# A change to a kernel

A Trainium2 kernel in Tile for eight cores. Each change is traced through the code before it is run; then its result is given, and at the end why.

## The inputs

From the reference program:

~~~python
D_MODEL = 1024
BATCH = 1
SEQ = 512
DEPTH = 2
GRID_W = 64
CTX_LEN = 256
HEAD_DIM = 64
GQA_Q_HEADS = 8
GQA_KV_HEADS = 2
GQA_GROUP = GQA_Q_HEADS // GQA_KV_HEADS
DIFF_HEADS = 4
DIFF_V_DIM = 2 * HEAD_DIM
CONV_CH = 512
CONV_WIDTH = 31
D_FF = -(-8 * D_MODEL // (3 * 256)) * 256
Q_BLOCK = 128
ROPE_THETA = 10000.0
EPS = 1e-6
ATTN_SCALE = HEAD_DIM ** -0.5
GQA_Q_W = GQA_Q_HEADS * HEAD_DIM
GQA_KV_W = GQA_KV_HEADS * HEAD_DIM
DIFF_QK_W = DIFF_HEADS * 2 * HEAD_DIM
DIFF_V_W = DIFF_HEADS * DIFF_V_DIM
CONV_IN_W = 2 * CONV_CH
IN_WIDTHS = (GQA_Q_W, GQA_KV_W, GQA_KV_W, DIFF_QK_W, DIFF_QK_W, DIFF_V_W, CONV_IN_W)
D_IN = sum(IN_WIDTHS)
IN_OFFSETS = tuple(int(v) for v in np.cumsum(IN_WIDTHS)[:-1])
N_BRANCH = 3
kernel_name = "hybrid_gqa_diffattn_conformer_prefix_dit"
~~~

The reference program's inputs, by name, type and shape, before any split over the cores:

~~~text
x: bfloat16 [1, 512, 1024]
c: bfloat16 [1, 1024]
ctx: bfloat16 [1, 256, 1024]
c_ctx: bfloat16 [1024]
w_mod: bfloat16 [2, 1024, 6144]
b_mod: bfloat16 [2, 6144]
g_norm1: bfloat16 [2, 1024]
w_in: bfloat16 [2, 1024, 3328]
w_gate: bfloat16 [2, 1024, 3072]
b_gate: bfloat16 [2, 3072]
g_q_gqa: bfloat16 [2, 64]
g_k_gqa: bfloat16 [2, 64]
g_q_diff: bfloat16 [2, 64]
g_k_diff: bfloat16 [2, 64]
lambda_q1: bfloat16 [2, 64]
lambda_k1: bfloat16 [2, 64]
lambda_q2: bfloat16 [2, 64]
lambda_k2: bfloat16 [2, 64]
g_subln: bfloat16 [2, 128]
w_dw: bfloat16 [2, 31, 512]
b_dw: bfloat16 [2, 512]
g_conv_ln: bfloat16 [2, 512]
b_conv_ln: bfloat16 [2, 512]
w_a: bfloat16 [2, 512, 1024]
w_b: bfloat16 [2, 512, 1024]
w_c: bfloat16 [2, 512, 1024]
w_out: bfloat16 [2, 1024, 1024]
g_norm2: bfloat16 [2, 1024]
w_ffn_in: bfloat16 [2, 1024, 5632]
w_ffn_out: bfloat16 [2, 2816, 1024]
~~~

## The kernel

This version passes the check below. Parts that the changes do not touch are left out, as marked.

~~~python
import math
import ml_dtypes
import numpy as np
from concourse import bass, mybir
AF = mybir.ActivationFunctionType
ALU = mybir.AluOpType
AX = mybir.AxisListType
BF = mybir.dt.bfloat16
F32 = mybir.dt.float32
I32 = mybir.dt.int32
FR = mybir.dt.float32r
G8 = [list(range(8))]
W8 = ("core_a", "core_b", "hbm")
EPS = 1e-6
D = 1024
NT = 768
CT = 256
FF = 2816
FS = 352
def input_shard_spec():
    return {
        "x": (None, None, W8),
# ... lines 23 to 35 left out
def _rope_table():
    t = np.arange(512)
    row, col = (t // 64).astype(np.float32), (t % 64).astype(np.float32)
    inv = (10000.0 ** (-np.arange(16, dtype=np.float32) / 16)).astype(np.float32)
    ang = np.stack([row[:, None] * inv, col[:, None] * inv], axis=1)
    c, s = np.cos(ang), np.sin(ang)
    cc = np.stack([c, c], axis=2).reshape(512, 64)
    ss = np.stack([-s, s], axis=2).reshape(512, 64)
    return np.concatenate([cc, ss], axis=1).astype(np.float32)
def kernel(tc, ins, outs):
    Kernel(tc, ins, outs).run()
class Kernel:
    def __init__(self, tc, ins, outs):
        self.tc, self.nc, self.ins, self.out = tc, tc.nc, ins, outs[0]
        self.cm = None
        self.recent = []
    def open_block(self, name, sems, bufs, skip=0):
        if self.cm is not None:
            self.cm.__exit__(None, None, None)
        self.r = {k: pool.tile(shape, dt, name=f"r_{name}_{k}", **kw) for k, (pool, shape, dt, kw) in bufs.items()}
        self.cm = self.tc.collective(
            replica_groups=G8, shared_outs=[t[:] for t in self.r.values()], sems=sems + skip, stream=name
        )
        self.cc = self.cm.__enter__()
        self.free = list(self.cc.sems)[skip:]
    def close_block(self):
        self.cm.__exit__(None, None, None)
        self.cm = None
    def send(self, *transfers):
        sem = self.free.pop(0)
        tot = 0
        for dst, src, pat, sizes in transfers:
            tot += self.cc.remote_dma_broadcast_einops(dst, src, remote_sem=sem, repeat=pat, sizes=sizes)
        self.cc.wait_inc(sem, tot, acquire=[t[0] for t in transfers])
    def load(self, out, in_, pace=None):
        nc = self.nc
        if pace is not None:
            if len(self.recent) >= pace:
                nc.sync.keepalive_nop([nc.sync.lower_ap(self.recent[-pace])])
            self.recent.append(out)
        nc.sync.dma_start(out=out, in_=in_)
    def fence(self, ap):
        self.nc.sync.keepalive_nop([self.nc.sync.lower_ap(ap)])
    def psA(self):
        return self.pA.tile([128, 2, 512], F32, name="psA", tag="A")
    def psS(self):
        return self.pS.tile([128, 512], F32, name="psS", tag="S")
    def psT(self):
        return self.pS.tile([128, 1024], BF, name="psT", tag="S")
    def warm(self, n):
        ps = self.psS()
        for _ in range(n):
            self.nc.tensor.matmul(ps[:], lhsT=self.idb[:], rhs=self.wsrc[:], start=True, stop=True)
    def rsqrt(self, v, n, eps):
        y = self.sb.tile([128, n], F32, name="rs_y", tag=f"rs_y{n}", bufs=3)
        x = self.sb.tile([128, n], F32, name="rs_x", tag=f"rs_x{n}", bufs=3)
        self.nc.gpsimd.tensor_scalar(out=x[:], in0=v, scalar1=eps, scalar2=None, op0=ALU.add)
        self.nc.gpsimd.tensor_tensor(out=y[:], in0=x[:], in1=self.mhalf[:, 0:n], op=ALU.pow)
        return y
# ... lines 95 to 125 left out
    def open_b0(self):
        sb = self.sb
        b = {f"sr{c}": (sb, [128, 8, 2], F32, {"tag": f"sr{c}"}) for c in range(3)}
        b.update({f"hT{c}": (self.ph, [128, 8, CT], FR, {}) for c in range(3)})
        self.open_block("b0", 6, b, skip=40)
# ... lines 131 to 160 left out
    def open_next(self):
        sb, ph = self.sb, self.ph
        b = {f"f2{k}": (ph, [128, 8, CT], BF, {"tag": f"hT{k}_1"}) for k in range(2)}
        b["fb2"] = (ph, [128, 6, CT], BF, {"tag": "hrb", "bufs": 3})
        for c in range(3):
            b[f"sr{c}"] = (sb, [128, 8, 2], F32, {"tag": f"sr{c}"})
            b[f"hT{c}"] = (ph, [128, 8, CT], BF, {"tag": f"hT{c}_0"})
        self.open_block("nx", 7, b)
    def setup(self):
        nc, sb, ins = self.nc, self.sb, self.ins
# ... lines 171 to 173 left out
        load = self.load
# ... lines 175 to 177 left out
        W = self.W = [{}, {}]
        self.idb = sb.tile([128, 128], BF, name="idb")
        load(self.idb[:], idb_d[:, :])
        xin = self.ph.tile([128, 6, 128], BF, name="xin")
        load(xin[:, 0:2, :], ins["ctx"][0].rearrange("(b p) f -> p b f", p=128))
        load(xin[:, 2:6, :], ins["x"][0].rearrange("(b p) f -> p b f", p=128))
        cin = self.ph.tile([16, 128], BF, name="cin")
        load(cin[0:8, :], ins["c"][0].rearrange("(k p) -> k p", p=128))
        load(cin[8:16, :], ins["c_ctx"].rearrange("(k p) -> k p", p=128))
        vrow = self.ph.tile([16, 128], BF, name="vrow")
        load(vrow[0:12, :], ins["b_mod"].rearrange("l (q n) -> (l q) n", q=6)[:, bass.ds(pid * 128, 128)])
        load(vrow[12:14, :], ins["g_norm1"][:, :])
        load(vrow[14:16, :], ins["g_norm2"][:, :])
        self.idf = sb.tile([128, 128], F32, name="idf")
        load(self.idf[:], idf_d[:, :])
        self.wmod(0, [0, 1])
        self.onesb = sb.tile([128, 1], BF, name="onesb")
        nc.vector.memset(self.onesb[:], 1.0)
        onesf = self.ph.tile([128, 192], F32, name="onesf0")
        nc.gpsimd.memset(onesf[:], 0.0)
        nc.gpsimd.memset(onesf[:, 64:192], 1.0)
        self.onesr = sb.tile([128, 128], FR, name="onesr")
        nc.vector.tensor_copy(self.onesr[:], onesf[:, 64:192])
        self.half = sb.tile([128, 2, 128], FR, name="half")
        nc.vector.tensor_copy(self.half[:, 1], onesf[:, 0:128])
        nc.vector.memset(onesf[:, 0:64], 1.0)
        nc.vector.memset(onesf[:, 128:192], 0.0)
        nc.vector.tensor_copy(self.half[:, 0], onesf[:, 64:192])
        self.mhalf = sb.tile([128, 10], F32, name="mhalf")
        nc.gpsimd.memset(self.mhalf[:], -0.5)
        self.wsrc = sb.tile([128, 512], BF, name="wsrc")
        nc.vector.memset(self.wsrc[:], 0.0)
        self.mask2 = sb.tile([128, 2], F32, name="mask2")
        nc.gpsimd.memset(self.mask2[:], 0.0)
        nc.gpsimd.memset(self.mask2[0:64, 0:1], 1.0)
        nc.gpsimd.memset(self.mask2[64:128, 1:2], 1.0)
        self.xf = sb.tile([128, NT], F32, name="xf")
        for c in range(3):
            px = self.psT()
            for b in range(2):
                nc.tensor.transpose(px[:, b * 128 : (b + 1) * 128], xin[:, 2 * c + b, :], self.idb[:])
            nc.vector.tensor_copy(self.xf[:, c * CT : (c + 1) * CT], px[:, 0:CT])
        self.open_b0()
        for c in range(3):
            self.norm_a(0, c, f"sr{c}")
        cth = self.ph.tile([16, 128], F32, name="cth")
        nc.scalar.activation(out=cth[:], in_=cin[:], func=AF.Tanh, scale=0.5)
        csil = self.ph.tile([16, 2, 128], BF, name="csil")
        nc.vector.scalar_tensor_tensor(out=cth[:], in0=cth[:], scalar=1.0, in1=cin[:], op0=ALU.add, op1=ALU.mult)
        nc.vector.tensor_scalar_mul(out=cth[:], in0=cth[:], scalar1=0.5)
        nc.vector.tensor_copy(csil[:, 0], cth[:])
        nc.vector.tensor_tensor(out=csil[:, 1], in0=cth[:], in1=csil[:, 0], op=ALU.subtract)
        self.cT = sb.tile([128, 8, 4], BF, name="cT")
        pc = self.psT()
        for v in range(2):
            nc.tensor.transpose(pc[:, v * 16 : v * 16 + 16], csil[:, v], self.idb[0:16, 0:16])
        for v in range(2):
            nc.vector.tensor_copy(
                self.cT[:, :, 2 * v : 2 * v + 2], pc[:, v * 16 : v * 16 + 16].rearrange("p (s k) -> p k s", s=2)
            )
        pv = self.psT()
        nc.tensor.transpose(pv[:, 0:16], vrow[:], self.idb[0:16, 0:16])
        self.vec = sb.tile([128, 90], F32, name="vec")
        nc.vector.tensor_copy(self.vec[:, 0:16], pv[:, 0:16])
        self.mod = [sb.tile([128, 6, 2], F32, name=f"mod{l}") for l in range(2)]
        self.aa = [sb.tile([128, 2, 2], F32, name=f"aa{l}") for l in range(2)]
        self.gtm = [sb.tile([128, 2, 2], F32, name=f"gtm{l}") for l in range(2)]
    def setup_loads(self):
        nc, sb, ins = self.nc, self.sb, self.ins
        pid = self.spid
        load = self.load
        tab = self.tab0 = self.tables(0)
        next(tab)
        vrow2 = self.ph.tile([6, 128], BF, name="vrow2")
        load(vrow2[0:6, :], ins["b_gate"].rearrange("l (q n) -> (l q) n", q=3)[:, bass.ds(pid * 128, 128)])
        vrow3 = self.ph.tile([68, 2, 64], BF, name="vrow3")
        load(vrow3[0:2, 0, :], ins["b_dw"][:, :])
        load(vrow3[2:4, 0, :], ins["g_conv_ln"][:, :])
        load(vrow3[4:6, 0, :], ins["b_conv_ln"][:, :])
        load(vrow3[6:68, 0, :], ins["w_dw"].rearrange("l t c -> (l t) c"))
        self.vrows = vrow2, vrow3
    def setup2(self):
        nc, sb, ins = self.nc, self.sb, self.ins
        load = self.load
        tab = self.tab0
        vrow2, vrow3 = self.vrows
        gsub = self.ph.tile([128, 2, 128], BF, name="gsub")
        load(gsub[:], ins["g_subln"][:, :].partition_broadcast(128))
        lamt = self.ph.tile([128, 4, 2, 64], BF, name="lamt")
        for i, nm in enumerate(("lambda_q1", "lambda_k1", "lambda_q2", "lambda_k2")):
            load(lamt[:, i], ins[nm][:, :].partition_broadcast(128))
        next(tab)
        next(tab)
        self.idr = sb.tile([128, 128], FR, name="idr")
        nc.vector.tensor_copy(self.idr[:], self.idf[:])
        self.k0 = sb.tile([64, NT], FR, name="k0")
        self.q0 = sb.tile([64, NT], FR, name="q0")
        self.kd = sb.tile([128, NT], FR, name="kd")
        self.qd = sb.tile([128, 384], FR, name="qd")
        self.vg = sb.tile([128, 6, 64], BF, name="vg")
        self.vd = sb.tile([128, 6, 128], BF, name="vd")
        self.ul = sb.tile([128, 512 + 30], BF, name="ul")
        self.uc = sb.tile([128, 256 + 30], BF, name="uc")
        for t, n in ((self.ul, 512), (self.uc, 256)):
            nc.vector.memset(t[:, 0:15], 0.0)
            nc.vector.memset(t[:, 15 + n :], 0.0)
        self.setup3 = lambda: self._setup3(vrow2, vrow3, gsub, lamt)
    def _setup3(self, vrow2, vrow3, gsub, lamt):
        nc, sb = self.nc, self.sb
        nc.vector.tensor_copy(vrow3[:, 1, :], vrow3[:, 0, :])
        pv = self.psT()
        nc.tensor.transpose(pv[:, 0:6], vrow2[:], self.idb[0:6, 0:6])
        nc.tensor.transpose(pv[:, 6:74], vrow3[:].rearrange("p a b -> p (a b)"), self.idb[0:68, 0:68])
        nc.vector.tensor_copy(self.vec[:, 16:90], pv[:, 0:74])
        wh = sb.tile([128, 62], F32, name="wh")
        nc.vector.tensor_scalar_mul(out=wh[:], in0=self.vec[:, 28:90], scalar1=0.5)
        id2 = sb.tile([128, 64], F32, name="id2")
        nc.vector.tensor_tensor(out=id2[:], in0=self.idf[:, 0:64], in1=self.idf[:, 64:128], op=ALU.add)
        self.wh, self.id2 = wh, id2
        self.hb = sb.tile([128, 6], F32, name="hb")
        nc.vector.tensor_scalar_mul(out=self.hb[:], in0=self.vec[:, 16:22], scalar1=0.5)
        self.lnh = sb.tile([128, 4], F32, name="lnh")
        nc.vector.tensor_scalar_mul(out=self.lnh[:], in0=self.vec[:, 24:28], scalar1=0.5)
        yield
        self.wd = [self.build_wd(0)]
        yield
        self.gsubs, self.nlam = [], []
        init = [0.8 - 0.6 * math.exp(-0.3 * l) for l in range(2)]
        lp = self.ph.tile([128, 2, 2, 64], F32, name="lp")
        ld = self.ph.tile([128, 2, 2], F32, name="ld")
        for l in range(2):
            gsl = sb.tile([128, 128], F32, name=f"gsl{l}")
            nc.gpsimd.tensor_scalar(out=gsl[:], in0=gsub[:, l, :], scalar1=1.0 - init[l], scalar2=None, op0=ALU.mult)
            self.gsubs.append(gsl)
            for i in range(2):
                nc.gpsimd.tensor_tensor(out=lp[:, l, i], in0=lamt[:, 2 * i, l], in1=lamt[:, 2 * i + 1, l], op=ALU.mult)
        yield
        nc.vector.tensor_reduce(
            out=ld[:].rearrange("p l i -> p (l i)"), in_=lp[:].rearrange("p l i d -> p (l i) d"), axis=AX.X, op=ALU.add
        )
        nc.scalar.activation(out=ld[:], in_=ld[:], func=AF.Exp)
        for l in range(2):
            nl = sb.tile([128, 1], F32, name=f"nl{l}")
            nc.gpsimd.tensor_tensor(out=nl[:], in0=ld[:, l, 1:2], in1=ld[:, l, 0:1], op=ALU.subtract)
            nc.gpsimd.tensor_scalar(out=nl[:], in0=nl[:], scalar1=-init[l], scalar2=None, op0=ALU.add)
            self.nlam.append(nl)
    def wmod(self, l, qs):
        W = self.W[l].setdefault("mod", {})
        src = self.ins["w_mod"][l].rearrange("(k p) (q n) -> q p k n", p=128, q=6)
        for q in qs:
            W[q] = self.ph.tile([128, 8, 128], BF, name=f"wmod{l}_{q}", tag="wst", bufs=4 if l == 0 else 3)
            self.load(W[q][:], src[q][:, :, bass.ds(self.spid * 128, 128)], pace=3)
    def win_cols(self, l):
        win = self.ins["w_in"][l].rearrange("(k p) n -> p k n", p=128)
        p, sh, skv = self.spid, self.spid // 2, self.spid // 4
        col = lambda o, n: win[:, :, bass.ds(o, n)]
        return {
            "gq": col(p * 64, 64),
            "gk": col(skv * 64 + 512, 64),
            "dk": col(sh * 128 + 1280, 128),
            "gv": col(skv * 64 + 640, 64),
            "dv": col(sh * 128 + 1792, 128),
            "dq": col(sh * 128 + 768, 128),
            "ca": col(p * 64 + 2304, 64),
            "cg": col(p * 64 + 2816, 64),
        }
    def gate_cols(self, l):
        wg = self.ins["w_gate"][l].rearrange("(k p) (q n) -> q p k n", p=128, q=3)
        return [wg[q][:, :, bass.ds(self.spid * 128, 128)] for q in range(3)]
    def weights0(self):
        nc, w, ph = self.nc, self.W[0], self.ph
        w["qkv"] = ph.tile([128, 8, 448], FR, name="wqkv0")
        w["dq"] = ph.tile([128, 8, 128], FR, name="wdq0")
        w["cv"] = ph.tile([128, 8, 128], FR, name="wcv0")
        w["g"] = ph.tile([128, 3, 8, 128], FR, name="wg0")
        c = self.win_cols(0)
        def stage(dst, *srcs):
            st = ph.tile([128, 8, 128], BF, name="wst", tag="wst", bufs=4)
            o = 0
            for s in srcs:
                n = s.shape[-1]
                self.load(st[:, :, o : o + n], s, pace=3)
                o += n
            return lambda: nc.scalar.copy(dst, st[:, :, 0:o])
        via = lambda *a: stage(*a)()
        q = w["qkv"]
        via(q[:, :, 0:128], c["gq"], c["gk"])
        via(q[:, :, 128:256], c["dk"])
        self.setup_loads()
        via(w["dq"][:], c["dq"])
        via(q[:, :, 256:320], c["gv"])
        via(q[:, :, 320:448], c["dv"])
        self.cast_cv = stage(w["cv"][:], c["ca"], c["cg"])
        self.cast_g = lambda: [stage(w["g"][:, i], s) for i, s in enumerate(self.gate_cols(0))]
    def weights1(self):
        w, ph = self.W[1], self.ph
        w["qkv"] = ph.tile([128, 8, 448], BF, name="wqkv1")
        w["dq"] = ph.tile([128, 8, 128], BF, name="wdq1")
        w["cv"] = ph.tile([128, 8, 128], BF, name="wcv1")
        w["g"] = ph.tile([128, 3, 8, 128], BF, name="wg1")
        c = self.win_cols(1)
        o = 0
        for nm in ("gq", "gk", "dk", "gv", "dv"):
            n = c[nm].shape[-1]
            self.load(w["qkv"][:, :, o : o + n], c[nm], pace=1)
            o += n
        self.load(w["dq"][:], c["dq"], pace=1)
        self.load(w["cv"][:, :, 0:64], c["ca"], pace=1)
        self.load(w["cv"][:, :, 64:128], c["cg"], pace=1)
        for i, s in enumerate(self.gate_cols(1)):
            self.load(w["g"][:, i], s, pace=1)
    def weights2(self, l):
        w, ins = self.W[l], self.ins
        for nm in ("w_a", "w_b", "w_c"):
            t = w[nm] = self.ph.tile([128, 4, 128], BF, name=f"{nm}{l}", tag=nm)
            if nm == "w_b":
                self.load(t[:], ins[nm][l].rearrange("(h p) n -> p h n", p=128), pace=3)
            else:
                src = ins[nm][l].rearrange("(R a b) n -> a R b n", R=8, a=4)
                for a in range(4):
                    self.load(t[:, a, :], src[a], pace=3)
        w["out"] = self.ph.tile([128, 8, 128], BF, name=f"wout{l}", tag="wout")
        self.load(w["out"][:], ins["w_out"][l].rearrange("(k p) n -> p k n", p=128), pace=3)
    def weights3(self, l):
        w, ins = self.W[l], self.ins
        fin = ins["w_ffn_in"][l].rearrange("(k p) n -> p k n", p=128)
        w["fi"] = self.ph.tile([128, 8, 2, FS], BF, name=f"wfi{l}", tag="wfi")
        self.load(w["fi"][:, :, 0, :], fin[:, :, bass.ds(self.spid * FS, FS)], pace=3)
        self.load(w["fi"][:, :, 1, :], fin[:, :, bass.ds(self.spid * FS + FF, FS)], pace=3)
        w["fo"] = self.ph.tile([128, 8, 2, 128], BF, name=f"wfo{l}", tag="wfo")
        w["fo2"] = self.ph.tile([128, 6, 128], BF, name=f"wfo2{l}", tag="wfo2")
        srci = ins["w_ffn_out"][l].rearrange("(R i) n -> i R n", R=8)
        for k in range(2):
            self.load(w["fo"][:, :, k, :], srci[k * 128 : (k + 1) * 128], pace=3)
        srcr = ins["w_ffn_out"][l].rearrange("(R i) n -> R i n", R=8)
        for a in range(6):
            self.load(w["fo2"][:, a, :], srcr[:, 256 + a * 16 : 272 + a * 16, :], pace=3)
    def tables(self, l):
        nc, sb, ph = self.nc, self.sb, self.ph
        rr = ph.tile([128, 6, 128], F32, name="rr", tag="mm", bufs=2)
        gg = ph.tile([128, 2, 4, 64], F32, name="gg", tag="mm", bufs=2)
        gb = ph.tile([128, 4, 64], BF, name="gb", tag="gb")
        rt, rtd = rr[:, 0:4, :], rr[:, 4:6, :]
        for i, nm in enumerate(("g_q_gqa", "g_k_gqa", "g_k_diff", "g_q_diff")):
            self.load(gb[:, i], self.ins[nm][l : l + 1, :].partition_broadcast(128))
        self.load(rt, self.rope_d.rearrange("(b p) n -> p b n", p=128))
        src = self.rope_d.rearrange("(c r p) n -> p c r n", r=2, p=128)
        for c in range(2):
            self.load(rtd[:, c : c + 1, :], src[:, c, bass.ds(self.spid % 2, 1), :])
        yield
        gs, gsw = gg[:, 0], gg[:, 1]
        for i in range(4):
            nc.vector.tensor_scalar_mul(out=gs[:, i], in0=gb[:, i], scalar1=0.125 if i in (0, 3) else 1.0)
        gv = gs.rearrange("p i (a h f) -> p (i a) h f", h=2, f=16)
        gw = gsw.rearrange("p i (a h f) -> p (i a) h f", h=2, f=16)
        for h in range(2):
            nc.vector.tensor_copy(gw[:, :, h, :], gv[:, :, 1 - h, :])
        CG = sb.tile([128, 2, 10, 64], F32, name=f"CG{l}", tag="CG")
        SG = sb.tile([128, 2, 10, 64], F32, name=f"SG{l}", tag="SG")
        GC = sb.tile([128, 10, 64], F32, name=f"GC{l}", tag="GC")
        self.CG, self.SG, self.GC = CG, SG, GC
        tys = (0, 1, 2, 2)
        Gv = GC[:, 0:8, :].rearrange("p (b h) d -> p b h d", b=2)
        for hd, ty in enumerate(tys):
            nc.vector.tensor_copy(Gv[:, :, hd, :], gs[:, ty, :].unsqueeze(1).to_broadcast([128, 2, 64]))
        nc.vector.tensor_copy(GC[:, 8:10, :], gs[:, 3, :].unsqueeze(1).to_broadcast([128, 2, 64]))
        yield
        for T, o, g in ((CG, 0, gs), (SG, 64, gsw)):
            for c in range(2):
                tab = rt[:, 2 * c : 2 * c + 2, o : o + 64]
                Tv = T[:, c, 0:8, :].rearrange("p (b h) d -> p b h d", b=2)
                for hd, ty in enumerate(tys):
                    nc.vector.tensor_tensor(
                        out=Tv[:, :, hd, :], in0=tab, in1=g[:, ty, :].unsqueeze(1).to_broadcast([128, 2, 64]), op=ALU.mult
                    )
                nc.vector.tensor_tensor(
                    out=T[:, c, 8:10, :],
                    in0=rtd[:, c, o : o + 64].unsqueeze(1).to_broadcast([128, 2, 64]),
                    in1=g[:, 3, :].unsqueeze(1).to_broadcast([128, 2, 64]),
                    op=ALU.mult,
                )
                yield
    def build_wd(self, l):
        wd = self.sb.tile([128, 31, 64], BF, name=f"wd{l}", tag="wd")
        self.nc.vector.tensor_tensor(
            out=wd[:],
            in0=self.id2[:].unsqueeze(1).to_broadcast([128, 31, 64]),
            in1=self.wh[:, l * 31 : (l + 1) * 31].unsqueeze(2).to_broadcast([128, 31, 64]),
            op=ALU.mult,
        )
        return wd
    def mods(self, l, qs):
        nc = self.nc
        q0, n = qs[0], len(qs)
        pm = self.psS()
        for i, q in enumerate(qs):
            for k in range(8):
                nc.tensor.matmul(
                    pm[:, 4 * i : 4 * i + 4], lhsT=self.W[l]["mod"][q][:, k, :], rhs=self.cT[:, k, :], start=(k == 0), stop=(k == 7)
                )
        yield
        m = self.mod[l]
        mv = m[:, q0 : q0 + n, :]
        pv = pm[:, 0 : 4 * n].rearrange("p (q v s) -> p q v s", v=2, s=2)
        nc.vector.tensor_tensor(
            out=mv, in0=pv[:, :, 0, :], in1=self.vec[:, l * 6 + q0 : l * 6 + q0 + n].unsqueeze(2).to_broadcast([128, n, 2]), op=ALU.add
        )
        nc.vector.tensor_tensor(out=mv, in0=pv[:, :, 1, :], in1=mv, op=ALU.add)
        if 1 in qs:
            self.scale_col(l, 0)
        if 4 in qs:
            self.scale_col(l, 1)
        for i, q in ((0, 2), (1, 5)):
            if q in qs:
                nc.vector.tensor_scalar_mul(out=self.gtm[l][:, i, :], in0=m[:, q, :], scalar1=0.5)
        yield
    def scale_col(self, l, i):
        nc = self.nc
        nc.vector.tensor_scalar(
            out=self.aa[l][:, i, :],
            in0=self.mod[l][:, 1 + 3 * i, :],
            scalar1=1.0,
            scalar2=self.vec[:, 12 + 2 * i + l : 13 + 2 * i + l],
            op0=ALU.add,
            op1=ALU.mult,
        )
    def norm_a(self, i, c, key):
        nc, sb = self.nc, self.sb
        xs = self.xf[:, c * CT : (c + 1) * CT]
        sq = sb.tile([128, CT], BF, name="sq", tag="sq", bufs=2)
        nc.scalar.activation(out=sq[:], in_=xs, func=AF.Square, scale=1.0 / 32)
        ps = self.psS()
        for b in range(2):
            nc.tensor.matmul(ps[:, b : b + 1], lhsT=sq[:, b * 128 : (b + 1) * 128], rhs=self.onesb[:], start=True, stop=True)
        st = sb.tile([128, 2], F32, name="st", tag="st", bufs=3)
        nc.vector.tensor_copy(st[:], ps[:, 0:2])
        self.send((self.r[key][:], st[:], "R p f -> S p R f", None))
    def norm_b(self, l, i, c, key, dst):
        nc, sb = self.nc, self.sb
        s = 1 if c == 0 else 0
        xs = self.xf[:, c * CT : (c + 1) * CT]
        ss = sb.tile([128, 2], F32, name="ss", tag="ss", bufs=3)
        nc.vector.tensor_reduce(out=ss[:], in_=self.r[key][:].rearrange("p r b -> p b r"), axis=AX.X, op=ALU.add)
        rs = self.rsqrt(ss[:], 2, EPS)
        yield
        dg = sb.tile([128, 2, 128], FR, name="dg", tag="dg", bufs=2)
        for b in range(2):
            nc.vector.tensor_scalar(out=dg[:, b], in0=self.idf[:], scalar1=rs[:, b : b + 1], scalar2=None, op0=ALU.mult)
        pb = self.psS()
        nc.tensor.matmul(pb[:, 0:CT], lhsT=self.onesr[:], rhs=dg[:].rearrange("p b t -> p (b t)"), start=True, stop=True)
        yield
        hf = sb.tile([128, CT], F32, name="hf", tag="hf")
        nc.vector.scalar_tensor_tensor(
            out=hf[:], in0=xs, scalar=self.aa[l][:, i, s : s + 1], in1=pb[:, 0:CT], op0=ALU.mult, op1=ALU.mult
        )
        wide = l == 0 and i == 0
        ho = sb.tile([128, CT], FR if wide else BF, name="ho", tag="ho", bufs=3)
        nc.vector.tensor_scalar(out=ho[:], in0=hf[:], scalar1=self.mod[l][:, 3 * i, s : s + 1], scalar2=None, op0=ALU.add)
        self.send((self.r[dst][:], ho[:], "R p f -> S p R f", None))
        yield
    def stagger(self, gens, warm=0):
        gens = list(gens)
        n = len(gens)
        for t in range(n + 2):
            if warm:
                self.warm(warm)
            for i in range(n - 1, -1, -1):
                if 0 <= t - i < 3:
                    next(gens[i])
    def qkv_mm(self, l, c, hT, queries):
# ... lines 548 to 560 left out
        if queries:
            n = 10
            if l == 0:
                hq = ph.tile([128, 8, 128], FR, name="hq", tag="hq")
                nc.scalar.copy(hq[:], hT[:, :, bass.ds(self.apar * 128, 128)])
            for k in range(8):
                nc.tensor.matmul(
                    ps[:, 1, 0:128],
                    lhsT=hq[:, k, :] if l == 0 else hT[:, k, bass.ds(self.par * 128, 128)],
                    rhs=w["dq"][:, k, :],
                    start=(k == 0),
                    stop=(k == 7),
                )
        return ps, n
    def qkv_post(self, l, c, ps, n):
# ... lines 576 to 579 left out
        sc = ph.tile([128, 3, 640], F32, name="sc", tag="hr", bufs=2)
# ... lines 581 to 584 left out
        ss = sb.tile([128, n], F32, name="qss", tag=f"qss{n}", bufs=2)
# ... lines 586 to 590 left out
        mm = ph.tile([128, 2, 640], FR, name="mm", tag="mm", bufs=2)
# ... lines 592 to 623 left out
    def conv_in(self, l, c, hT):
# ... lines 625 to 628 left out
        tg = sb.tile([64, CT], F32, name="cvt", tag="cvt")
# ... lines 630 to 636 left out
    def conv_unit(self, l, lat):
# ... lines 638 to 657 left out
        y = sb.tile([128, 2, hs], F32, name="cy", tag=f"cy{int(lat)}")
# ... lines 659 to 668 left out
        st = sb.tile([128, 2 * n], F32, name="cst", tag="cst", bufs=2)
        yield 1
        nc.vector.tensor_scalar_mul(out=st[:], in0=pst[:, 0 : 2 * n], scalar1=1.0 / 512)
        self.send((self.r[f"csr{int(lat)}"][:], st[:], "R p f -> S p R f", None))
        yield 1
        yield 1
        sr = self.r[f"csr{int(lat)}"]
        ss = sb.tile([128, 2, n], F32, name="css", tag="css", bufs=2)
# ... lines 677 to 679 left out
        var = sb.tile([128, n], F32, name="cvar", tag="cvar", bufs=2)
        nc.gpsimd.tensor_tensor(out=var[:], in0=ss[:, 0], in1=ss[:, 0], op=ALU.mult)
        nc.gpsimd.tensor_tensor(out=var[:], in0=ss[:, 1], in1=var[:], op=ALU.subtract)
        nc.gpsimd.tensor_scalar(out=var[:], in0=var[:], scalar1=0.0, scalar2=None, op0=ALU.max)
        rs = self.rsqrt(var[:], n, EPS)
        rm = sb.tile([128, n], F32, name="crm", tag="crm", bufs=2)
        nc.gpsimd.tensor_tensor(out=rm[:], in0=ss[:, 0], in1=rs[:], op=ALU.mult)
        yield 1
        yield 1
        pb = self.psS()[:].rearrange("p (v t) -> p v t", v=2)
        for v, sc in enumerate((rs, rm)):
            if v:
                yield 1
            dg = sb.tile([128, 4, 128], FR, name="cdg", tag="cdg")
            for j in range(n):
                nc.vector.tensor_scalar(out=dg[:, (j % 2) * nb + j // 2], in0=self.idf[:], scalar1=sc[:, j : j + 1], scalar2=None, op0=ALU.mult)
            for h in range(2):
                nc.tensor.matmul(
                    pb[:, v, 0:hs],
                    lhsT=self.half[:, h],
                    rhs=dg[:, h * nb : (h + 1) * nb].rearrange("p b t -> p (b t)"),
                    start=(h == 0),
                    stop=(h == 1),
                )
        yield 1
        z = sb.tile([128, hs], F32, name="cz", tag="cz")
        gl, bl = self.lnh[:, l : l + 1], self.lnh[:, 2 + l : 3 + l]
        nc.vector.scalar_tensor_tensor(out=z[:], in0=y[:, 0], scalar=gl, in1=pb[:, 0, 0:hs], op0=ALU.mult, op1=ALU.mult)
        nc.vector.scalar_tensor_tensor(out=z[:], in0=pb[:, 1, 0:hs], scalar=gl, in1=z[:], op0=ALU.mult, op1=ALU.subtract)
        th = sb.tile([128, hs], F32, name="cth2", tag="cth2")
        nc.scalar.activation(out=th[:], in_=z[:], func=AF.Tanh, scale=-1.0, bias=bl)
        nc.scalar.activation(out=z[:], in_=z[:], func=AF.Identity, scale=-1.0, bias=bl)
        yield 1
        o = sb.tile([128, hs], BF, name="co", tag="co", bufs=2)
        nc.vector.scalar_tensor_tensor(out=o[:], in0=th[:], scalar=1.0, in1=z[:], op0=ALU.add, op1=ALU.mult)
        pat = "R (a b) f -> S (R b) a f"
        if lat:
            for h in range(2):
                self.send((self.r[f"oc{1 + h}"][:], o[64 * h : 64 * h + 64, :], pat, {"a": 4}))
        else:
            oc = self.r["oc0"]
            self.send((oc[:, :, 0:128], o[0:64, :], pat, {"a": 4}), (oc[:, :, 128:256], o[64:128, :], pat, {"a": 4}))
    def score(self, q, k, nkey):
        nc, sb = self.nc, self.sb
        ps = self.psA()
        pf = ps[:].rearrange("p a b -> p (a b)")
        for s0 in range(0, nkey, 512):
            s1 = min(nkey, s0 + 512)
            nc.tensor.matmul(pf[:, s0:s1], lhsT=q, rhs=k[:, s0:s1], start=True, stop=True)
        return pf[:, 0:nkey]
    def rowmax(self, pf):
        mx = self.sb.tile([128, 1], F32, name="mx", tag="mx", bufs=4)
        self.nc.vector.reduce_max(mx[:], pf, axis=AX.X, negate=True)
        return mx
    def expo(self, pf, mx, p):
        sm = self.sb.tile([128, 1], F32, name="sm", tag="sm", bufs=4)
        self.nc.scalar.activation(out=p, in_=pf, func=AF.Exp, bias=mx[:], accum_out=sm[:])
        return sm
    def recip(self, sm):
        r = self.sb.tile([128, 1], F32, name="rc", tag="rc", bufs=4)
        self.nc.vector.reciprocal(r[:], sm[:])
        return r
    def flip(self, p, nk):
        pt = self.psT()
        for t in range(nk):
            self.nc.tensor.transpose(pt[:, t * 128 : (t + 1) * 128], p[:, t * 128 : (t + 1) * 128], self.idb[:])
        return pt
    def unflip(self, pt, nk):
        h = nk // 2
        a = self.sb.tile([128, 3, 128], BF, name="pTa", tag="pTa", bufs=2)
        b = self.sb.tile([128, 3, 128], BF, name="pTb", tag="pTb", bufs=2)
        v = pt[:].rearrange("p (n t) -> p n t", t=128)
        self.nc.vector.tensor_copy(a[:, 0:h], v[:, 0:h])
        self.nc.scalar.copy(b[:, 0:h], v[:, h : 2 * h])
        return [a[:, t] for t in range(h)] + [b[:, t] for t in range(h)]
    def gqa_unit(self, l, c, b):
        nc, sb = self.nc, self.sb
        nk = 2 if c == 0 else 6
        n = nk * 128
        t0 = c * CT + b * 128
        pf = self.score(self.q0[:, t0 : t0 + 128], self.k0, n)
        yield
        mx = self.rowmax(pf)
        yield
        p = sb.tile([128, NT], BF, name="pe", tag="pe", bufs=3)
        sm = self.expo(pf, mx, p[:, 0:n])
        yield
        r = self.recip(sm)
        nc.vector.tensor_scalar(out=p[:, 0:n], in0=p[:, 0:n], scalar1=r[:], scalar2=None, op0=ALU.mult)
        yield
        pt = self.flip(p, nk)
        yield
        pT = self.unflip(pt, nk)
        yield
        if b == 0:
            self.pog = self.psS()
        po = self.pog[0:64, b * 128 : (b + 1) * 128]
        for t in range(nk):
            nc.tensor.matmul(po, lhsT=self.vg[:, t, :], rhs=pT[t], start=(t == 0), stop=(t == nk - 1))
        yield
        if b == 1:
            ogs = sb.tile([64, CT], BF, name="ogs", tag="ogs", bufs=2)
            nc.scalar.copy(ogs[:], self.pog[0:64, 0:CT])
            self.send((self.r[f"og{c}"][:], ogs[:], "R (a b) f -> S (R b) a f", {"a": 4}))
        yield
    def diff_unit(self, l, c, m):
        nc, sb = self.nc, self.sb
        nk = 2 if c == 0 else 6
        n = nk * 128
        rows = slice(64 * m, 64 * m + 64)
        pf = self.score(self.qd[rows, c * 128 : (c + 1) * 128], self.kd[rows], n)
        yield
        mx = self.rowmax(pf)
        yield
        if m == 0:
            self.pp[c] = self.ph.tile([128, 2, NT], F32, name="pp", tag="hr", bufs=2)
        pp = self.pp[c]
        sm = self.expo(pf, mx, pp[:, m, 0:n])
        yield
        r = self.recip(sm)
        if m == 0:
            nc.scalar.activation(out=pp[:, 0, 0:n], in_=pp[:, 0, 0:n], func=AF.Copy, scale=r[:])
            while True:
                yield
        nc.vector.tensor_tensor(out=r[:], in0=r[:], in1=self.nlam[l][:], op=ALU.mult)
        p = sb.tile([128, NT], BF, name="pe", tag="pe", bufs=3)
        nc.vector.scalar_tensor_tensor(
            out=p[:, 0:n], in0=pp[:, 1, 0:n], scalar=r[:], in1=pp[:, 0, 0:n], op0=ALU.mult, op1=ALU.add
        )
        yield
        pt = self.flip(p, nk)
        yield
        pT = self.unflip(pt, nk)
        yield
        po = self.psS()
        for t in range(nk):
            nc.tensor.matmul(po[:, 0:128], lhsT=pT[t], rhs=self.vd[:, t, :], start=(t == 0), stop=(t == nk - 1))
        sq = sb.tile([128, 128], F32, name="dsq", tag="dsq", bufs=2)
        ss = sb.tile([128, 1], F32, name="dss", tag="dss", bufs=2)
        nc.scalar.activation(out=sq[:], in_=po[:, 0:128], func=AF.Square, scale=1.0 / math.sqrt(128.0), accum_out=ss[:])
        rs = self.rsqrt(ss[:], 1, EPS)
        yield
        db = sb.tile([128, 128], BF, name="db", tag="db", bufs=2)
        nc.vector.scalar_tensor_tensor(out=db[:], in0=po[:, 0:128], scalar=rs[:], in1=self.gsubs[l][:], op0=ALU.mult, op1=ALU.mult)
        pt = self.psT()
        nc.tensor.transpose(pt[:, 0:128], db[:], self.idb[:])
        ods = sb.tile([128, 128], BF, name="ods", tag="ods", bufs=2)
        nc.scalar.copy(ods[:], pt[:, 0:128])
        self.send((self.r[f"od{c}"][:], ods[:], "R p f -> S p R f", None))
        yield
    def attention(self, l):
        chunks = (1, 2) if l else (0, 1, 2)
        self.pp = {}
        units = []
        for c in chunks:
            units += [self.diff_unit(l, c, 0), self.diff_unit(l, c, 1), self.gqa_unit(l, c, 0), self.gqa_unit(l, c, 1)]
        fill = list(self.fillers)
        conv = {}
        if not l:
            conv[3] = self.conv_unit(l, False)
        if l:
            active = [self.cv]
        else:
            active = [self.conv_unit(l, True)]
            next(active[0])
        step = lambda i: next(units[i]) if 0 <= i < len(units) else None
        pend = iter(())
        mods = [] if l else [(1, [0, 1, 2])]
        step(0)
        self.ro = self.r
        self.mg = {}
        early = {13: 0, 16: 1} if l == 0 else {12: 1}
        for j in range(len(units) + 5):
            step(j + 1)
            step(j)
            step(j - 2)
            step(j)
            step(j - 1)
            step(j - 2)
            step(j - 4)
            step(j - 3)
            if j in conv:
                active.append(conv[j])
                next(conv[j])
            for cv in active:
                next(cv, 0)
            if j in early:
                if j + 1 == len(units) + 5:
                    for cv in active:
                        for _ in cv:
                            pass
                self.merge(l, early[j])
            for _ in range(2 if not l else 1):
                if fill:
                    fill.pop(0)()
            if l == 0 and j == 3:
                assert not fill
                yield
            next(pend, None)
            if mods and j >= 11:
                pend = self.mods(*mods.pop(0))
                next(pend)
        for cv in active:
            for _ in cv:
                pass
        for f in fill:
            f()
        next(pend, None)
        for m in mods:
            list(self.mods(*m))
    def gate(self, l, c, q, hT):
        nc, w = self.nc, self.W[l]
        if q == 0:
            self.tg[c] = self.sb.tile([128, 3, CT], F32, name=f"tg{c}", tag=f"tg{c}")
        ps = self.psS()
        for k in range(8):
            nc.tensor.matmul(ps[:, 0:CT], lhsT=w["g"][:, q, k, :], rhs=hT[:, k, :], start=(k == 0), stop=(k == 7))
        nc.scalar.activation(
            out=self.tg[c][:, q, :], in_=ps[:, 0:CT], func=AF.Tanh, scale=0.5, bias=self.hb[:, l * 3 + q : l * 3 + q + 1]
        )
    def merge(self, l, c):
        nc, sb, w, tg = self.nc, self.sb, self.W[l], self.tg[c]
        srcs = (
            ("w_a", self.ro[f"og{c}"][:]),
            ("w_b", self.ro[f"od{c}"][:].rearrange("p (h r) t -> p h (r t)", r=2)),
            ("w_c", self.ro[f"oc{c}"][:]),
        )
        for q, (nm, src) in enumerate(srcs):
            ps = self.psS()
            for k in range(4):
                nc.tensor.matmul(ps[:, 0:CT], lhsT=w[nm][:, k, :], rhs=src[:, k, :], start=(k == 0), stop=(k == 3))
            nc.vector.scalar_tensor_tensor(
                out=tg[:, q], in0=tg[:, q, :], scalar=1.0, in1=ps[:, 0:CT], op0=ALU.add, op1=ALU.mult
            )
        nc.vector.tensor_tensor(out=tg[:, 0], in0=tg[:, 0], in1=tg[:, 1], op=ALU.add)
        mg = self.mg[c] = sb.tile([128, CT], BF, name="mg", tag="mg", bufs=2)
        nc.vector.tensor_tensor(out=mg[:], in0=tg[:, 0], in1=tg[:, 2], op=ALU.add)
    def merge_send(self, c):
        self.send((self.r[f"m{c}"][:], self.mg[c][:], "R p f -> S p R f", None))
    def out_proj(self, l, c):
        nc, w = self.nc, self.W[l]
        mr = self.r[f"m{c}"]
        ps = self.psS()
        for k in range(8):
            nc.tensor.matmul(ps[:, 0:CT], lhsT=w["out"][:, k, :], rhs=mr[:, k, :], start=(k == 0), stop=(k == 7))
        return ps
    def residual(self, l, i, c, ps):
        nc = self.nc
        s = 1 if c == 0 else 0
        xs = self.xf[:, c * CT : (c + 1) * CT]
        nc.vector.scalar_tensor_tensor(
            out=xs, in0=ps[:, 0:CT], scalar=self.gtm[l][:, i, s : s + 1], in1=xs, op0=ALU.mult, op1=ALU.add
        )
    def ffn_in(self, l, c, hT, tab):
        nc, sb, w = self.nc, self.sb, self.W[l]
        hid = sb.tile([128, 3, CT], BF, name="hid", tag="hid", bufs=2)
        for j in range(3):
            n = 128 if j < 2 else 96
            ps = self.psS()[:].rearrange("p (g t) -> p g t", g=2)
            for g in range(2):
                for k in range(8):
                    nc.tensor.matmul(
                        ps[0:n, g, :], lhsT=w["fi"][:, k, g, j * 128 : j * 128 + n], rhs=hT[:, k, :], start=(k == 0), stop=(k == 7)
                    )
            th = self.ph.tile([128, CT], F32, name="fth", tag="fth")
            nc.scalar.activation(out=th[0:n], in_=ps[0:n, 0, :], func=AF.Tanh, scale=0.5)
            s = self.ph.tile([128, CT], F32, name="fs", tag="fs", bufs=2)
            nc.vector.scalar_tensor_tensor(out=s[0:n], in0=th[0:n], scalar=1.0, in1=ps[0:n, 0, :], op0=ALU.add, op1=ALU.mult)
            nc.vector.tensor_tensor(out=hid[0:n, j], in0=s[0:n], in1=ps[0:n, 1, :], op=ALU.mult)
            next(tab, None)
        return hid
    def ffn_send(self, c, hid):
        fb = self.r[f"fb{c}"]
        if "f20" in self.r:
            f = [self.r["f20"], self.r["f21"]]
            self.send(
                *[(f[k][:], hid[:, k, :], "R p f -> S p R f", None) for k in range(2)],
                (fb[:], hid[0:96, 2, :], "R (a b) f -> S (R b) a f", {"a": 6}),
            )
            return lambda r, k: f[k][:, r, :], fb
        f = self.r[f"f{c}"]
        self.send(
            (f[:], hid[:, 0:2, :], "R p k f -> S p R k f", None),
            (fb[:], hid[0:96, 2, :], "R (a b) f -> S (R b) a f", {"a": 6}),
        )
        return lambda r, k: f[:, r, k, :], fb
    def ffn_out(self, l, c, hr, hr2):
        nc, w = self.nc, self.W[l]
        ps = self.psS()
        n = 0
        for r in range(8):
            for k in range(2):
                nc.tensor.matmul(ps[:, 0:CT], lhsT=w["fo"][:, r, k, :], rhs=hr(r, k), start=(n == 0), stop=False)
                n += 1
        for a in range(6):
            nc.tensor.matmul(ps[:, 0:CT], lhsT=w["fo2"][:, a, :], rhs=hr2[:, a, :], start=False, stop=(a == 5))
        return ps
    def finish(self, c):
        nc, sb = self.nc, self.sb
        xb = sb.tile([128, CT], BF, name="xb", tag="sq", bufs=2)
        nc.scalar.copy(xb[:], self.xf[:, c * CT : (c + 1) * CT])
        pt = self.psT()
        for b in range(2):
            nc.tensor.transpose(pt[:, b * 128 : (b + 1) * 128], xb[:, b * 128 : (b + 1) * 128], self.idb[:])
        xo = sb.tile([128, 2, 128], BF, name="xo", tag="mg", bufs=2)
        nc.vector.tensor_copy(xo[:].rearrange("p b f -> p (b f)"), pt[:, 0:CT])
        xr = self.r[f"x{c}"]
        self.send((xr[:], xo[:], "R p b f -> S p R b f", None))
        for b in range(2):
            t0 = (c - 1) * CT + b * 128
            nc.sync.dma_start(out=self.out[0, t0 : t0 + 128, :].rearrange("p (r f) -> p r f", r=8), in_=xr[:, :, b, :])
    def project(self, l):
        hT = {c: self.r[f"hT{c}"] for c in range(3)}
        self.tg = {}
        q = lambda c: not (l == 1 and c == 0)
        first = l == 0
        post, parts = {}, {}
        def mm(c):
            post[c] = self.qkv_post(l, c, *self.qkv_mm(l, c, hT[c], q(c)))
        def post_a(c):
            next(post[c])
        def post_b(c):
            parts[c] = next(post[c])
        tr = lambda c: self.qkv_tr(l, c, parts[c], q(c))
        cin = lambda c: self.conv_in(l, c, hT[c])
        gate = lambda c, i: self.gate(l, c, i, hT[c])
        gl = [(c, i) for c in ((0, 1, 2) if first else (1, 2)) for i in range(3)]
        def g():
            gate(*gl.pop(0))
        mm(0)
        if first:
            list(self.tab0)
            post_a(0)
            s3 = self.setup3()
            mm(1)
            self.cast_cv()
            next(s3)
            casts = self.cast_g()
            post_b(0)
            post_a(1)
            cin(0)
            self.warm(6)
# ... lines 1022 to 1075 left out
        def close(c):
            self.residual(l, 0, c, ps[c])
            self.norm_a(1, c, f"sr{c}")
# ... lines 1079 to 1116 left out
~~~

## The check

Each version is built for the chip and then run in the instruction-level simulator with its race detector on. The run must end, and the outputs must be finite and agree with the reference within bounds. A version can fail by a data race, a semaphore race, a deadlock, NaN or inf, wrong values, a read of memory that it has not written, or a refusal by the build. The simulator fills memory that was never written with NaN and refuses most reads of bytes that still belong to an earlier tile. Tile gives a tile its slot at its first write; tiles of one tag take their slots in the order in which the code first writes them, while other ready work may be reordered; a deadlock over slots is found when the kernel is built.

## Change 1, to the kernel above

~~~diff
--- before.py
+++ after.py
@@ -351,21 +351,23 @@
         w["cv"] = ph.tile([128, 8, 128], FR, name="wcv0")
         w["g"] = ph.tile([128, 3, 8, 128], FR, name="wg0")
         c = self.win_cols(0)
+        self.pace = 3
         def stage(dst, *srcs):
             st = ph.tile([128, 8, 128], BF, name="wst", tag="wst", bufs=4)
             o = 0
             for s in srcs:
                 n = s.shape[-1]
-                self.load(st[:, :, o : o + n], s, pace=3)
+                self.load(st[:, :, o : o + n], s, pace=self.pace)
                 o += n
             return lambda: nc.scalar.copy(dst, st[:, :, 0:o])
         via = lambda *a: stage(*a)()
         q = w["qkv"]
         via(q[:, :, 0:128], c["gq"], c["gk"])
         via(q[:, :, 128:256], c["dk"])
+        via(w["dq"][:], c["dq"])
+        self.pace = 6
+        via(q[:, :, 256:320], c["gv"])
         self.setup_loads()
-        via(w["dq"][:], c["dq"])
-        via(q[:, :, 256:320], c["gv"])
         via(q[:, :, 320:448], c["dv"])
         self.cast_cv = stage(w["cv"][:], c["ca"], c["cg"])
         self.cast_g = lambda: [stage(w["g"][:, i], s) for i, s in enumerate(self.gate_cols(0))]
@@ -848,7 +850,7 @@
         step(0)
         self.ro = self.r
         self.mg = {}
-        early = {13: 0, 16: 1} if l == 0 else {12: 1}
+        early = {15: 0, 16: 1} if l == 0 else {12: 1}
         for j in range(len(units) + 5):
             step(j + 1)
             step(j)
~~~

### Trace

1. Hunk 1 adds `self.pace = 3`, read by `stage` at each call, which feeds the `wst` tag (4 slots) and `self.recent`. It moves the `dq` stage, then the `gv` stage, ahead of `self.setup_loads()`, and sets `self.pace = 6` before `gv`. `gv`, `dv`, `ca`, `cg` and the gate stages in `cast_g` therefore use 6. Hunk 2 moves layer 0's `merge(0, 0)` from j=13 to j=15, touching `psS`, `tg[0]` and tag `mg`.

2. Names and indices. `self.pace` is set before any `stage` call, and the deferred `cast_g` reads 6. `self.recent[-pace]` is guarded by `len(self.recent) >= pace`. Printed paced loads give m0, m1, gq, gk, dk, dq, so the length is 6 at `gv` and `recent[-6]` is m0. Every named tile was written by its own load. `run` is partly left out, so extra `wmod` entries may shift the count.

3. Slots by hand. The `wst` tiles are A=m0, B=m1, C=gq/gk, D=dk, E=dq, F=gv, G=dv, H=ca/cg, then the gates. E is the fifth and needs a slot back from A to D. Under pace 3 each nop names a tile whose slot is still held or is just about to be recycled. Now the nop before `gv` names m0 (A), the one before `dv` names m1 (B), those before `ca` and `cg` name gq and gk (C), and the one before g0 names dk (D).

4. Question: can E ever get a slot? A tile is released only after all its accessors, and A's last accessor is now the `gv` nop, written after E's load on the same sync engine. Strict program order would be a cycle: E's load waits for A, while A waits for a nop behind E's load. The order is not strict, however. Only first writes within one tag are held in sequence, and other ready work may be moved forward. That nop writes no `wst` tile and depends only on m0's load, so it can be placed ahead of the blocked load.

5. The same test further along. F takes B after the `dv` nop, which needs only m1's load. G takes C after the `ca` and `cg` nops, which need only gq and gk. H can take D after the g0 nop, which needs only dk, or G's slot after its cast. Each nop hoisted for a blocked load depends on a load already issued, so no cycle closes through data. What remains is a dependence on the scheduler's reordering, which leaves some risk.

6. The other accessors of A to D. A and B are read by `mods(0, ...)` matmuls, which need `cT`, built in `setup` from `cin` loaded before any weights. C and D are read by `nc.scalar.copy`. None needs a tile loaded in `setup_loads`. The call site of `mods(0, ...)` is left out.

7. Moved `setup_loads`. `vrow2`, `vrow3`, `gb`, `rr` and `rtd` now land after `dq` and `gv`. Their first readers are the later `next(tab)` calls in `setup2` and the transposes in `_setup3`, still written after these loads. Tag `mm` still sees `rr` first, then `gg`. VectorE can wait longer on `gb`, but what frees `wst` is PE and ScalarE work fed by earlier vector operations. No reader precedes its writer.

8. The cast order on ScalarE is unchanged: gq/gk, dk, dq, gv, dv. `setup_loads` puts only DMAs and tile allocations there, so nothing new stands between casts. Having more loads outstanding touches no correctness rule: their destinations are disjoint and Tile generates the waits.

9. Hunk 2. Layer 0 has 12 units, so j runs 0 to 16 and both 15 and 16 are reached. The drain test `j + 1 == len(units) + 5` fires at 16 only, before `merge(0, 1)`. At 15, chunk 0's `og0` and `od0` sends are long written. `oc0` comes from the conv unit that starts at j=3 and gains two more trips, so the later merge only widens the margin.

10. Merge resources. `mg` still gets chunk 0, then chunk 1, in 2 slots. `merge` takes three `psS` tiles in turn, each read by VectorE right after its group. Two merges now sit on adjacent trips; the vector reader of the one tile that `pend` from `mods` holds is written at j=12, before both. Each group begins with `start=(k == 0)` in its own bank, so no accumulation is disturbed.

11. Weighing. The arithmetic, operands and data order are unchanged. The riskiest new access is the nop on `self.recent[-6]`, which outlives the 4-slot rotation of `wst` and would be a build-time deadlock if sync order were fixed. It closes because `keepalive_nop` on a landed tile is ready work that may go ahead of the blocked load. The forecast is a pass, with deadlock as the main alternative.

Verdict before the run: it passes the check (chance of passing: 64 in 100).

### Result

The version deadlocked.

~~~text
concourse.bass_interp.DeadlockException: Deadlock detected!
Tile wst_257 (needed by I-259, InstDMACopy from kernel.py::76) is waiting for a slot of tag 'wst' (without tag= or offset=, a tile's tag is its name) of pool 'p0' (bufs=4); all of that tag's slots are held by wmod0_0_128, wmod0_1_130, wst_248, wst_253.
If the tiles on a line above must be live at the same time, raise bufs= for their tag or give some of them another tag.
Core 0, ins I-260, InstTensorCopy from kernel.py::362 deadlocked waiting for instruction I-259, InstDMACopy from kernel.py::76 to complete in instruction I-260
Core 0, ins I-262, InstNoOp from kernel.py::74 deadlocked waiting for instruction I-259, InstDMACopy from kernel.py::76 to start in instruction I-262
Core 0, ins I-263, InstDMACopy from kernel.py::76 deadlocked waiting for instruction I-262, InstNoOp from kernel.py::74 to start in instruction I-263
Core 0, ins I-263, InstDMACopy from kernel.py::76 deadlocked waiting for instruction I-259, InstDMACopy from kernel.py::76 to start in instruction I-263
Core 0, ins I-264, InstTensorCopy from kernel.py::362 deadlocked waiting for instruction I-263, InstDMACopy from kernel.py::76 to complete in instruction I-264
Core 0, ins I-264, InstTensorCopy from kernel.py::362 deadlocked waiting for instruction I-260, InstTensorCopy from kernel.py::362 to start in instruction I-264
Core 0, ins I-268, InstDMACopy from kernel.py::76 deadlocked waiting for instruction I-263, InstDMACopy from kernel.py::76 to start in instruction I-268
Core 0, ins I-271, InstDMACopy from kernel.py::76 deadlocked waiting for instruction I-270, InstDMACopy from kernels/tile_own_0f6b
~~~

## Trying a fix

wst_257, the `dq` stage, waits in load I-259 for a slot held by wmod0_0_128, wmod0_1_130, wst_248 and wst_253. Step 4 describes this cycle but dismisses it; the message says I-262, the nop before `gv`, waits for I-259 to start. Six paced loads precede that nop, so `recent[-6]` is m0; the next nop names m1, those before `ca` and `cg` name gq and gk, and the first gate's names dk. All four tiles thus have an accessor queued behind I-259. `self.pace = 6` set this off; the last message line is cut. A nop must name no tile whose slot an earlier load needs. At 5, the `ca` nop names gk after `dv` needs its slot. At 4, every printed stage fits, without more `wst` space.

~~~diff
--- before.py
+++ after.py
@@ -366,5 +366,5 @@
         via(q[:, :, 128:256], c["dk"])
         via(w["dq"][:], c["dq"])
-        self.pace = 6
+        self.pace = 4
         via(q[:, :, 256:320], c["gv"])
         self.setup_loads()
~~~

With pace 4 the nops before `gv`, `dv`, `ca` and `cg` name gq, gk, dk and dq; the gate nops name gv, dv and ca. Each stands before the load that recycles its tile, so no slot waits on a later nop. Space is unchanged, and the moved loads and later merge stay. The risk is left-out order: `dq` now waits for `mods` matmuls ahead of the table loads, and unseen paced loads may shift the gates. A pass is likely. Chance of passing: 83 in 100.

The patched version passed the check.

The run confirms that a look-back of 4 lets the scheduler place every `wst` load; the patched version was not run on a chip. The patch cures the fault for the check and adds no order beyond the pacing that the kernel already had. It gives up the look-back of 6, and keeps both moved stages and the later merge. No run tested 5, the moved stages alone or the merge alone. That `mods` frees the slot for `dq` rests on left-out lines.

## Why change 1 failed

Three rules decide. Tile releases a tile's slot only after every accessor of it. The pacing nop is an accessor, through `lower_ap(self.recent[-pace])`. The nop keeps its place in the sync order: the message has it waiting for the earlier `dq` load to start. A blocked load therefore cannot count on a slot whose tile is named by a nop behind it, even when the data that the nop names has long landed.

Before the change, `pace=3` kept the look-back short enough. The nops up to `dq` name m0, m1 and gq, and all stand before the `dq` load. Neither wmod tile has a later nop, so each comes free once the matmuls that read it are done, and the tile of each later stage likewise finds a slot whose nops are already past.

On a chip. The build stops while the instructions are being ordered, so no program exists and nothing reaches a chip.

The trace in hindsight. Steps 4 and 5 went wrong. Step 3 had listed which later nop names each of A to D. Step 4 posed exactly the right question, then closed it with "it can be placed ahead of the blocked load". That assumed that a sync-engine nop may overtake an earlier DMA on the same engine; the permission to reorder other ready work does not show that it covers this nop. The printed `load` points the other way: `keepalive_nop` stands before `dma_start` to hold that load back, and pacing works only if the nop keeps its order. Comparing a look-back of 6 loads with `bufs=4` would have shown the danger.

Step 5 repeats the assumption for F, G and H, and step 11 rests its pass on it, although it names this very nop as the riskiest access. Step 7 names only PE and ScalarE work as what frees `wst`, but the sync nops must finish too. It also gives the transposes as the first readers in `_setup3`; the vector copy that reads `vrow3[:, 0, :]` stands before them, though still after the loads, so no fault follows. Step 8 is wrong that having more loads outstanding touches no correctness rule: the longer look-back lengthens the life of each named tile, and the `wst` loads share four slots. The merge steps, 9 and 10, agree with the passing run, which did not test that hunk alone.

To carry over. When a pacing nop's look-back grows, list for each blocked load which held tiles of its tag are named by nops that keep their place after it on the same queue; if every slot of the tag is kept by such a nop, or by other work that itself waits for the blocked load, the build deadlocks.
